# A change to a kernel

A Trainium2 kernel in Tile for eight cores. Each change is traced through the code before it is run; then its result is given, and at the end why.

## The inputs

From the reference program:

~~~python
D_MODEL = 1024
BATCH = 1
SEQ = 512
DEPTH = 1
CHUNK = 64
EPS = 1e-6
LRU_WIDTH = D_MODEL
LRU_HEADS = 8
LRU_HEAD_DIM = LRU_WIDTH // LRU_HEADS
LRU_CONV = 4
LRU_C = 8.0
CONV_WIDTH = D_MODEL
CONV_GROUPS = 8
CONV_K = 3
N_BRANCHES = 2
IN_COLS = 2 * LRU_WIDTH + 3 * CONV_WIDTH + N_BRANCHES * D_MODEL
PEER_HEADS = 8
PEER_NKEYS = 128
PEER_N = PEER_NKEYS * PEER_NKEYS
PEER_DKEY = 256
PEER_HALF = PEER_DKEY // 2
PEER_TOPK = 16
PEER_BLOCK = 128
kernel_name = "hybrid_rglru_shortconv_peer"
_drawn_inputs = setup_float32
def setup_float32(seed: int = 0) -> dict:
    key = jax.random.key(0)
    ks = jax.random.split(key, 20)
    f = jnp.float32
    L = DEPTH
    def nrm(k, shape, scale):
        return jax.random.normal(k, shape, f) * scale
    x = nrm(ks[0], (BATCH, SEQ, D_MODEL), 1.0)
    norm1_g = 1.0 + nrm(ks[1], (L, D_MODEL), 0.02)
    w_in = nrm(ks[2], (L, D_MODEL, IN_COLS), D_MODEL ** -0.5)
    conv_a_w = nrm(ks[3], (L, LRU_CONV, LRU_WIDTH), LRU_CONV ** -0.5)
    conv_a_b = nrm(ks[4], (L, LRU_WIDTH), 0.01)
    w_a = nrm(ks[5], (L, LRU_HEADS, LRU_HEAD_DIM, LRU_HEAD_DIM), LRU_HEAD_DIM ** -0.5)
    b_a = nrm(ks[6], (L, LRU_WIDTH), 0.01)
    w_x = nrm(ks[7], (L, LRU_HEADS, LRU_HEAD_DIM, LRU_HEAD_DIM), LRU_HEAD_DIM ** -0.5)
    b_x = nrm(ks[8], (L, LRU_WIDTH), 0.01)
    a_init = jax.random.uniform(ks[9], (L, LRU_WIDTH), f, 0.9, 0.999)
    sig = a_init ** (1.0 / LRU_C)
    lru_lambda = jnp.log(sig) - jnp.log1p(-sig)
    conv_b_w = nrm(ks[10], (L, CONV_K, CONV_WIDTH), CONV_K ** -0.5)
    w_out = nrm(ks[11], (L, D_MODEL, D_MODEL), D_MODEL ** -0.5)
    norm2_g = 1.0 + nrm(ks[12], (L, D_MODEL), 0.02)
    peer_wq = nrm(ks[13], (L, D_MODEL, PEER_HEADS * PEER_DKEY), D_MODEL ** -0.5)
    peer_subkeys = nrm(ks[14], (L, PEER_HEADS, 2, PEER_NKEYS, PEER_HALF), PEER_HALF ** -0.5)
    peer_u = nrm(ks[15], (L, PEER_N, D_MODEL), D_MODEL ** -0.5)
    peer_v = nrm(ks[16], (L, PEER_N, D_MODEL), PEER_HEADS ** -0.5)
    final_g = 1.0 + nrm(ks[17], (D_MODEL,), 0.02)
    return {"x": x, "norm1_g": norm1_g, "w_in": w_in, "conv_a_w": conv_a_w, "conv_a_b": conv_a_b,
            "w_a": w_a, "b_a": b_a, "w_x": w_x, "b_x": b_x, "lru_lambda": lru_lambda,
            "conv_b_w": conv_b_w, "w_out": w_out, "norm2_g": norm2_g, "peer_wq": peer_wq,
            "peer_subkeys": peer_subkeys, "peer_u": peer_u, "peer_v": peer_v, "final_g": final_g}
def setup_float32(seed=0):
    import zlib
    import numpy as np
    out = dict(_drawn_inputs(seed))
    spreads = {}
    factors = {'b_a': 51.297, 'b_x': 38.198, 'final_g': 8.238}
    for name, (base, spread) in spreads.items():
        noise = np.random.default_rng([zlib.crc32(name.encode()), seed]).standard_normal(out[name].shape)
        drawn = base * np.exp(spread * noise) if base else spread * noise
        out[name] = __import__('jax').numpy.asarray(drawn.astype(out[name].dtype))
    for name, factor in factors.items():
        out[name] = (out[name] * factor).astype(out[name].dtype)
    return out
def setup_inputs():
    return {k: jnp.asarray(v).astype(jnp.bfloat16) for k, v in setup_float32(0).items()}
~~~

## The kernel

This version passes the check below.

~~~python
from concourse import mybir
import concourse.bass as bass
from concourse.masks import make_identity
BF = mybir.dt.bfloat16
F32 = mybir.dt.float32
U32 = mybir.dt.uint32
A = mybir.AluOpType
AF = mybir.ActivationFunctionType
AX = mybir.AxisListType
GROUPS = [list(range(8))]
EPS = 1e-6
def input_shard_spec():
    a = ("core_a", "core_b", "hbm")
    return {
        "conv_a_w": (None, None, a),
        "conv_a_b": (None, a),
        "w_a": (None, a, None, None),
        "b_a": (None, a),
        "w_x": (None, a, None, None),
        "b_x": (None, a),
        "lru_lambda": (None, a),
        "conv_b_w": (None, None, a),
        "peer_wq": (None, None, a),
        "peer_subkeys": (None, a, None, None, None),
        "peer_u": (None, a, None),
        "peer_v": (None, a, None),
    }
def kernel(tc, ins, outs):
    nc = tc.nc
    pid = nc.sync.partition_id()
    out = outs[0][0]
    E = mybir.EngineType
    with tc.sbuf_pool(name="sb", bufs=1) as sb, tc.psum_pool(name="ps", bufs=1) as ps:
        mgr = [sb.tile([128, 8, 32], BF, name=f"mgr{h}") for h in range(2)]
        xall = [sb.tile([128, 8, 8, 32], BF, name=f"xall{h}") for h in range(2)]
        pk = [sb.tile([128, 96], BF, name=f"pk{h}") for h in range(2)]
        gt = [sb.tile([128, 8, 256], BF, name=f"gt{m}") for m in range(4)]
        orx = [sb.tile([64, 8, 256], BF, name=f"orx{m}") for m in range(3)]
        orl = [sb.tile([128, n], BF, name=f"orl{d}") for d, n in enumerate((512, 384, 128))]
        fin = [sb.tile([128, 1024], BF, name=f"fin{m}") for m in range(3)]
        fil = [sb.tile([128, 512], BF, name=f"fil{d}") for d in range(2)]
        shared = [t[:] for t in mgr + xall + pk + gt + orx + orl + fin + fil]
        with tc.collective(replica_groups=GROUPS, shared_outs=shared, sems=21) as cc:
            sems = list(cc.sems)
            def send(dst, src, **how):
                sem = sems.pop(0)
                inc = cc.remote_dma_broadcast_einops(dst, src, remote_sem=sem, **how)
                cc.wait_inc(sem, inc, acquire=[dst])
            K = dict(tc=tc, nc=nc, ins=ins, out=out, sb=sb, ps=ps, pid=pid, send=send, mgr=mgr,
                     xall=xall, pk=pk, gt=gt, orx=orx, orl=orl, fin=fin, fil=fil)
            with tc.manual_schedule(engines={E.PE, E.DVE, E.Activation, E.SP, E.Pool}):
                with tc.sbuf_pool(name="arena", bufs=1) as arena:
                    body(arena=arena, **K)
def rstd(nc, r, ms, nhalf, eps=EPS):
    nc.gpsimd.tensor_scalar(out=r, in0=ms, scalar1=eps, scalar2=None, op0=A.add)
    nc.gpsimd.tensor_tensor(out=r, in0=r, in1=nhalf[0 : r.shape[0], 0:1], op=A.pow)
class At:
    def __init__(self, arena, offset):
        self.arena, self.offset = arena, offset
    def tile(self, shape, dtype, name, bufs=1):
        n = {BF: 2, F32: 4, U32: 4}[dtype]
        for s in shape[1:]:
            n *= s
        n = (n + 31) // 32 * 32
        if not hasattr(self, "seen"):
            self.seen = {}
        if name not in self.seen:
            self.seen[name] = self.offset
            self.offset += n * bufs
        return self.arena.tile(shape, dtype, name=name, bufs=bufs, offset=self.seen[name])
def body(*, tc, nc, ins, out, sb, arena, ps, pid, send, mgr, xall, pk, gt, orx, orl, fin, fil):
    V, S, T, P = nc.vector, nc.scalar, nc.tensor, nc.gpsimd
    ld = nc.sync.dma_start
    a_x, a_w, a_v, ea = At(arena, 0), At(arena, 16384), At(arena, 30720), At(arena, 63488)
    def mm_tile(name="mm", bufs=4):
        return ps.tile([128, 512], F32, name=name, bufs=bufs)
    def tp_tile():
        return ps.tile([128, 8, 128], BF, name="tp", bufs=2)
    lam = ea.tile([1, 128], BF, name="lam")
    nc.scalar.dma_start(out=lam[:], in_=ins["lru_lambda"][:, :])
    a_g = At(arena, 47104)
    g1 = a_g.tile([128, 1024], BF, name="g1")
    nc.scalar.dma_start(out=g1[:], in_=ins["norm1_g"][0:1, :].broadcast_to([128, 1024]))
    rows = ea.tile([10, 128], BF, name="rows")
    nhalf = sb.tile([128, 1], F32, name="nhalf")
    P.memset(nhalf[:], -0.5)
    P.dma_start(out=rows[0:4], in_=ins["conv_a_w"][0])
    P.dma_start(out=rows[7:10], in_=ins["conv_b_w"][0])
    x = a_x.tile([128, 4, 1024], BF, name="x")
    xsrc = ins["x"][0].rearrange("(m p) d -> m p d", p=128)
    win = a_w.tile([128, 8, 7, 128], BF, name="win")
    wsrc = ins["w_in"][0].rearrange("(k p) (s c) -> s p k c", p=128, s=7)
    def ld_x(m):
        ld(out=x[:, m], in_=xsrc[m])
    def ld_w(s):
        ld(out=win[:, :, s], in_=wsrc[s][:, :, bass.ds(pid * 128, 128)])
    ld_x(0)
    ld_x(1)
    ld_w(0)
    ld_w(1)
    ld(out=rows[4:5], in_=ins["conv_a_b"][:, :])
    ld(out=rows[5:6], in_=ins["b_a"][:, :])
    ld(out=rows[6:7], in_=ins["b_x"][:, :])
    ld_x(2)
    wa = ea.tile([128, 2, 128], BF, name="wa")
    ld(out=wa[:, 0], in_=ins["w_a"][0, 0])
    ld(out=wa[:, 1], in_=ins["w_x"][0, 0])
    ld_x(3)
    for s in (4, 2, 3, 5, 6):
        ld_w(s)
    xo = ea.tile([64, 1024], BF, name="xo")
    for m in range(4):
        ld(out=xo[m * 16 : m * 16 + 16], in_=ins["x"][0][bass.ds(pid * 16 + m * 128, 16), :])
    g2T = sb.tile([128, 4, 2], BF, name="g2T")
    g2src = ins["norm2_g"][0].rearrange("(b k j r) -> b j k r", b=4, k=4, r=2)
    for b in range(4):
        nc.gpsimd.dma_start(out=g2T[b * 32 : b * 32 + 32], in_=g2src[b])
    wop = a_v.tile([128, 8, 4, 128, 2], BF, name="wop")
    wo_src = ins["w_out"][0].rearrange("(k p) d -> p k d", p=128)
    a_wo = At(arena, 0), At(arena, 55296)
    wout = []
    for q in range(4):
        wout.append(a_wo[q // 2].tile([128, 2, 1024], BF, name=f"wout{q // 2}", bufs=2))
        ld(out=wout[q][:], in_=wo_src[:, 2 * q : 2 * q + 2])
    usrc = ins["peer_u"][0].rearrange("(n i) (b c) -> b i n c", i=32, b=4)
    ur = {}
    def ld_u(e):
        ur[e] = a_v.tile([128, 8, 256], BF, name="ur", bufs=4)
        for b in range(4):
            ld(out=ur[e][b * 32 : b * 32 + 32], in_=usrc[b][:, 8 * e : 8 * e + 8])
    wq = sb.tile([128, 8, 256], BF, name="wq")
    sk = ea.tile([128, 2, 128], BF, name="sk")
    seen = sb.tile([1, 8], BF, name="seen")
    def hold(ap):
        ld(out=seen[:], in_=ap)
    ident = sb.tile([128, 128], BF, name="ident")
    make_identity(nc, ident[:])
    onesb = sb.tile([128, 128], BF, name="onesb")
    V.memset(onesb[:], 1.0)
    onesf = sb.tile([32, 128], F32, name="onesf")
    V.memset(onesf[:], 1.0)
    xap = ea.tile([128, 515], BF, name="xap")
    V.memset(xap[:, 0:3], 0.0)
    cvp = ea.tile([128, 514], BF, name="cvp")
    V.memset(cvp[:, 0:2], 0.0)
    wt = mm_tile("va", 2)
    def warm_up(n):
        for _ in range(n):
            T.matmul(wt[:, 0:128], lhsT=onesb[:], rhs=onesb[:], start=True, stop=True)
    warm_up(18)
    lt = mm_tile()
    T.matmul(lt[:, 0:1], lhsT=lam[:], rhs=onesb[0:1, 0:1], start=True, stop=True)
    sp = ea.tile([128, 1], F32, name="sp")
    S.activation(sp[:], lt[:, 0:1], AF.Softplus, scale=-1.0)
    c4 = ea.tile([128, 1], F32, name="c4")
    V.tensor_scalar(out=c4[:], in0=sp[:], scalar1=-4.0, scalar2=None, op0=A.mult)
    warm_up(28)
    warm = ea.tile([128, 1], F32, name="warm")
    ss = ea.tile([128, 4], F32, name="ss")
    mse = ea.tile([128, 4], F32, name="mse")
    xT = a_x.tile([128, 8, 512], BF, name="xT")
    junk = a_g.tile([128, 1024], BF, name="junk")
    xn, r1 = {}, {}
    def squares(m):
        S.activation(junk[:], x[:, m], AF.Square, scale=1.0 / 32, accum_out=ss[:, m : m + 1])
        r1[m] = mse[:, m : m + 1]
        rstd(nc, r1[m], ss[:, m : m + 1], nhalf)
    def gain(m):
        xn[m] = ea.tile([128, 1024], BF, name="xn", bufs=2)
        V.tensor_tensor(out=xn[m][:], in0=x[:, m], in1=g1[:], op=A.mult)
    def scale(m):
        for d in (0, 512):
            V.tensor_scalar(out=xn[m][:, d : d + 512], in0=xn[m][:, d : d + 512],
                            scalar1=r1[m], scalar2=None, op0=A.mult)
    flipped = {}
    def flip(m, eng):
        tp = flipped[m] = tp_tile()
        for k in range(8):
            T.transpose(tp[:, k], xn[m][:, k * 128 : k * 128 + 128], ident[:])
        if eng is not None:
            flip_out(m, eng)
    def flip_half(m, d, eng):
        dst = xT[:, d : d + 4, m * 128 : m * 128 + 128]
        (V.tensor_copy if eng is V else S.copy)(dst, flipped[m][:, d : d + 4])
    def flip_out(m, eng):
        flip_half(m, 0, eng)
        flip_half(m, 4, eng)
    def proj(s, h, acc):
        for k in range(8):
            T.matmul(acc, lhsT=win[:, k, s], rhs=xT[:, k, h * 256 : h * 256 + 256], start=k == 0,
                     stop=k == 7)
    def f32t(name):
        return ea.tile([128, 256], F32, name=name, bufs=1)
    def bft(name):
        return ea.tile([128, 256], BF, name=name, bufs=1)
    vec = sb.tile([128, 10], F32, name="vec")
    hb = ea.tile([128, 2], F32, name="hb")
    dg = ea.tile([128, 7, 128], BF, name="dg")
    def diag(*cols):
        for q, col in cols:
            V.tensor_scalar(out=dg[:, q], in0=ident[:], scalar1=vec[:, col : col + 1],
                            scalar2=None, op0=A.mult)
    def vectors():
        vt = tp_tile()
        T.transpose(vt[:, 0, 0:10], rows[:], ident[0:10, 0:10])
        V.tensor_copy(vec[:], vt[:, 0, 0:10])
        diag((0, 0), (1, 1), (2, 2), (3, 3))
        P.tensor_scalar(out=hb[:], in0=vec[:, 5:7], scalar1=0.5, scalar2=None, op0=A.mult)
    hh = ea.tile([128, 512], F32, name="hh")
    W = [dict() for _ in range(2)]
    def lru_conv(h):
        w, c = W[h], h * 256
        acc = mm_tile()
        for q in range(4):
            T.matmul(acc[:, 0:256], lhsT=dg[:, q], rhs=xap[:, c + q : c + q + 256], start=q == 0,
                     stop=q == 3)
        w["xc"] = bft(f"xc{h}")
        S.activation(w["xc"][:], acc[:, 0:256], AF.Identity, bias=vec[:, 4:5])
    def lru_gates(h):
        lru_gates_mm(h)
        lru_gates_dve(h)
    def lru_gates_mm(h):
        w = W[h]
        acc = mm_tile()
        for q in range(2):
            T.matmul(acc[:, q * 256 : q * 256 + 256], lhsT=wa[:, q], rhs=w["xc"][:], start=True,
                     stop=True)
        w["tr"], w["ti"] = f32t(f"tr{h}"), f32t(f"ti{h}")
        S.activation(w["tr"][:], acc[:, 0:256], AF.Tanh, scale=0.5, bias=hb[:, 0:1])
        w["tl"], w["al"] = f32t(f"tl{h}"), f32t(f"al{h}")
        S.activation(w["tl"][:], w["tr"][:], AF.Tanh, scale=c4[:], bias=c4[:])
        S.activation(w["al"][:], w["tr"][:], AF.Exp, scale=c4[:], bias=c4[:])
        S.activation(w["ti"][:], acc[:, 256:512], AF.Tanh, scale=0.5, bias=hb[:, 1:2])
    def lru_gates_dve(h):
        w = W[h]
        w["a2"] = f32t(f"a2{h}")
        V.tensor_tensor(out=w["a2"][:], in0=w["al"][:], in1=w["al"][:], op=A.mult)
        V.scalar_tensor_tensor(out=w["a2"][:], in0=w["a2"][:], scalar=1.0, in1=w["tl"][:],
                               op0=A.add, op1=A.mult)
        w["ix"] = f32t(f"ix{h}")
        V.scalar_tensor_tensor(out=w["ix"][:], in0=w["ti"][:], scalar=1.0, in1=w["xc"][:],
                               op0=A.add, op1=A.mult)
    def lru_root(h):
        w = W[h]
        w["sq"] = f32t(f"sq{h}")
        S.activation(w["sq"][:], w["a2"][:], AF.Sqrt, scale=-1.0)
    def lru_scan(h):
        w, c = W[h], h * 256
        V.scalar_tensor_tensor(out=w["ix"][:], in0=w["sq"][:], scalar=0.25, in1=w["ix"][:],
                               op0=A.mult, op1=A.mult)
        V.tensor_tensor_scan(hh[:, c : c + 256], w["al"][:], w["ix"][:],
                             0.0 if h == 0 else hh[:, c - 1 : c], A.mult, A.add)
    pga = ps.tile([128, 512], F32, name="va", bufs=2)
    def gate_in(h):
        w, c = W[h], h * 256
        proj(1, h, pga[:, c : c + 256])
    def gate_poly(h):
        w, c = W[h], h * 256
        w["g3"], w["th"], w["ga"] = f32t(f"g3{h}"), f32t(f"th{h}"), f32t(f"ga{h}")
        V.tensor_copy(w["ga"][:], pga[:, c : c + 256])
        V.tensor_tensor(out=w["g3"][:], in0=w["ga"][:], in1=w["ga"][:], op=A.mult)
        V.tensor_scalar(out=w["g3"][:], in0=w["g3"][:], scalar1=0.044715, scalar2=1.0, op0=A.mult,
                        op1=A.add)
        V.tensor_tensor(out=w["g3"][:], in0=w["g3"][:], in1=w["ga"][:], op=A.mult)
    def gate_tanh(h):
        w = W[h]
        S.activation(w["th"][:], w["g3"][:], AF.Tanh, scale=0.7978845608028654)
    def gate_out(h):
        w = W[h]
        V.scalar_tensor_tensor(out=w["g3"][:], in0=w["th"][:], scalar=1.0, in1=w["ga"][:],
                               op0=A.add, op1=A.mult)
    def xa_in(h):
        acc = mm_tile()
        proj(0, h, acc[:, 0:256])
        S.copy(xap[:, 3 + h * 256 : 259 + h * 256], acc[:, 0:256])
    def cv_in(h):
        cv_in_c(h)
        cv_in_v(h)
    def cv_in_c(h):
        w, c = W[h], h * 256
        acc = mm_tile()
        proj(4, h, acc[:, 0:256])
        w["cb"] = bft(f"cb{h}")
        S.copy(w["cb"][:], acc[:, 0:256])
    def cv_in_v(h):
        w, c = W[h], h * 256
        acc = mm_tile()
        proj(2, h, acc[:, 0:256])
        V.tensor_tensor(out=cvp[:, 2 + c : 258 + c], in0=acc[:, 0:256], in1=w["cb"][:], op=A.mult)
    def cv_conv(h):
        w, c = W[h], h * 256
        w["py"] = mm_tile("va", 2) if h == 0 else mm_tile()
        for q in range(3):
            T.matmul(w["py"][:, 0:256], lhsT=dg[:, 4 + q], rhs=cvp[:, c + q : c + q + 256],
                     start=q == 0, stop=q == 2)
    def cv_out(h):
        w = W[h]
        acc = mm_tile()
        proj(3, h, acc[:, 0:256])
        w["bb"] = bft(f"bb{h}")
        S.copy(w["bb"][:], acc[:, 0:256])
        w["yb"] = f32t(f"yb{h}")
    def cv_mul(h):
        w = W[h]
        V.tensor_tensor(out=w["yb"][:], in0=w["py"][:, 0:256], in1=w["bb"][:], op=A.mult)
    def sig(h, s):
        w = W[h]
        acc = mm_tile()
        proj(s, h, acc[:, 0:256])
        w[s] = f32t(f"sg{s}{h}")
        S.activation(w[s][:], acc[:, 0:256], AF.Tanh, scale=0.5)
    def merge_a(h):
        w = W[h]
        V.scalar_tensor_tensor(out=w["g3"][:], in0=w[5][:], scalar=1.0, in1=w["g3"][:], op0=A.add,
                               op1=A.mult)
    def merge_h(h):
        w, c = W[h], h * 256
        V.tensor_tensor(out=w["g3"][:], in0=w["g3"][:], in1=hh[:, c : c + 256], op=A.mult)
    def merge(h):
        w, c = W[h], h * 256
        V.scalar_tensor_tensor(out=w["yb"][:], in0=w[6][:], scalar=1.0, in1=w["yb"][:], op0=A.add,
                               op1=A.mult)
        mg = ea.tile([128, 8, 32], BF, name="mg", bufs=2)
        V.tensor_tensor(out=mg[:].rearrange("p s (m i) -> p m s i", m=2),
                        in0=w["g3"][:].rearrange("p (m s i) -> p m s i", m=2, s=8),
                        in1=w["yb"][:].rearrange("p (m s i) -> p m s i", m=2, s=8), op=A.add)
        send(mgr[h][:], mg[:], rearrange="R p S f -> S p R f")
        hold(mg[0:1, 0, 0:8])
    uT = sb.tile([128, 4, 16, 128, 2], BF, name="uT")
    def uflip(e):
        src = ur[e // 2][:, e % 2 * 4 : e % 2 * 4 + 4].rearrange("p n c -> p (n c)").bitcast(U32)
        V.transpose(
            out=uT[:, :, e].rearrange("p k n r -> p k (n r)").bitcast(U32).rearrange(
                "p k (n i) -> p k n i", i=32),
            in_=src.rearrange("p (n k j) -> p k n j", n=4, k=4))
    skT = sb.tile([128, 2, 128], BF, name="skT")
    def kflip():
        tp = tp_tile()
        for hf in range(2):
            T.transpose(tp[:, hf], sk[:, hf], ident[:])
        V.tensor_copy(skT[:], tp[:, 0:2])
    xoT = ea.tile([128, 8, 64], BF, name="xoT")
    def oflip():
        tp = tp_tile()
        for k in range(8):
            for b in range(4):
                c = b * 256 + k // 2 * 64 + k % 2
                T.transpose(tp[b * 32 : b * 32 + 32, k, 0:64], xo[:, c : c + 63 : 2],
                            ident[0:64, 0:64])
        S.copy(xoT[:], tp[:, :, 0:64])
    hh2 = [sb.tile([128, 8, 32], BF, name=f"hh2{h}") for h in range(2)]
    g2b = g2T[:].rearrange("p k r -> p (k r)").unsqueeze(2).broadcast_to([128, 8, 32])
    def wo_mm(h):
        w = W[h]
        acc = mm_tile()
        w["wo"] = acc[:, 0:256].rearrange("p (k t) -> p k t", t=32)
        for r in range(8):
            for k in range(8):
                T.matmul(w["wo"][:, k], lhsT=wop[:, r, k // 2, :, k % 2], rhs=mgr[h][:, r],
                         start=(r, k) == (0, 0), stop=r == 7, skip_group_check=True)
    def wo_order(eng, r):
        eng.tensor_copy(wop[:, r].rearrange("p k (b j) r -> p k b (j r)", b=4),
                        wout[r // 2][:, r % 2].rearrange("p (b k c) -> p k b c", b=4, k=4))
    a_ns = At(arena, 0), At(arena, 8192)
    def norm2(h):
        w = W[h]
        hT = a_ns[h].tile([128, 8, 32], F32, name=f"hT{h}")
        V.scalar_tensor_tensor(out=hT[:], in0=w["wo"], scalar=0.5,
                               in1=xoT[:, :, h * 32 : h * 32 + 32], op0=A.mult, op1=A.add)
        hsq = a_ns[h].tile([128, 8, 32], BF, name=f"hsq{h}")
        V.tensor_tensor(out=hsq[:], in0=hT[:], in1=hT[:], op=A.mult)
        hg = a_ns[h].tile([128, 8, 32], F32, name=f"hg{h}")
        V.tensor_tensor(out=hg[:], in0=hT[:], in1=g2b, op=A.mult)
        w["hT"], w["hsq"], w["hg"] = hT, hsq, hg
    def norm2_sum(h, inside):
        w = W[h]
        hT, hsq = w["hT"], w["hsq"]
        sm = mm_tile()
        for k in range(8):
            T.matmul(sm[0:32, 0:1], lhsT=hsq[:, k], rhs=onesb[:, 0:1], start=k == 0, stop=k == 7)
        ms2 = a_ns[h].tile([32, 2], F32, name=f"ms2{h}")
        V.tensor_scalar(out=ms2[:, 0:1], in0=sm[0:32, 0:1], scalar1=1.0 / 1024, scalar2=None,
                        op0=A.mult)
        r2 = ms2[:, 1:2]
        rstd(nc, r2, ms2[:, 0:1], nhalf)
        inside()
        dr = a_ns[h].tile([32, 32], F32, name=f"dr{h}")
        V.tensor_scalar(out=dr[:], in0=ident[0:32, 0:32], scalar1=r2, scalar2=None,
                        op0=A.mult)
        w["dr"] = dr
    def norm2_out(h):
        w = W[h]
        hT, hg, dr = w["hT"], w["hg"], w["dr"]
        bc = mm_tile()
        T.matmul(bc[:, 0:32], lhsT=onesf[:], rhs=dr[:], start=True, stop=True)
        xs = a_ns[h].tile([128, 8, 32], BF, name=f"xs{h}")
        V.tensor_tensor(out=xs[:], in0=hg[:],
                        in1=bc[:, 0:32].unsqueeze(1).broadcast_to([128, 8, 32]), op=A.mult)
        send(xall[h][:].rearrange("p r k f -> p r (k f)"), xs[:].rearrange("p k f -> p (k f)"),
             repeat="R p f -> S p R f")
        hold(xs[0:1, 0, 0:8])
        P.tensor_copy(hh2[h][:], hT[:])
    qT = [sb.tile([128, 2, 2, 128], BF, name=f"qT{h}") for h in range(2)]
    def query(h):
        acc = mm_tile()
        for hf in range(2):
            o = acc[:, hf * 256 : hf * 256 + 256]
            for k in range(8):
                T.matmul(o, lhsT=wq[:, k, hf * 128 : hf * 128 + 128], rhs=xall[h][:, :, k, :],
                         start=k == 0, stop=k == 7)
        for hf in range(2):
            o = acc[:, hf * 256 : hf * 256 + 256]
            S.copy(qT[h][:, hf].rearrange("p m (r i) -> p m r i", i=16),
                   o.rearrange("p (r m i) -> p m r i", r=8, m=2))
    def scores(h):
        sc = mm_tile()[:].rearrange("p (m f n) -> p m f n", m=2, f=2)
        for m in range(2):
            for hf in range(2):
                T.matmul(sc[:, m, hf], lhsT=qT[h][:, hf, m], rhs=skT[:, hf], start=True, stop=True)
        return sc
    a_k = At(arena, 16384)
    def best16(rows):
        for s, t, x, rest in rows:
            V.max(t[:, 0:8], s)
        for s, t, x, rest in rows:
            V.match_replace(rest[:], t[:, 0:8], s, -3.0e38)
        for s, t, x, rest in rows:
            V.max_index(x[:, 0:8], t[:, 0:8], s)
        for s, t, x, rest in rows:
            V.max(t[:, 8:16], rest[:])
        for s, t, x, rest in rows:
            V.max_index(x[:, 8:16], t[:, 8:16], rest[:])
    def topk(h, sc):
        top = sb.tile([128, 2, 2, 16], F32, name="top", bufs=2)
        idx = sb.tile([128, 2, 2, 16], U32, name="idx", bufs=2)
        rows = [(sc[:, m, f], top[:, m, f], idx[:, m, f],
                 a_k.tile([128, 128], F32, name=f"rest{m}{f}")) for m in range(2)
                for f in range(2)]
        best16(rows)
        return top, idx
    SLOTS = (0, 0, 1, 16), (16, 1, 3, 8), (40, 4, 4, 4), (56, 8, 8, 1)
    first = sb.tile([128, 16, 16], BF, name="first")
    dd = sb.tile([128, 2, 2, 16], BF, name="dd")
    idp = sb.tile([128, 2, 17], BF, name="idp")
    def slot_tables():
        last = 0
        for lo, a0, na, nb in SLOTS:
            P.iota(first[:, a0 : a0 + na], [[nb, na], [0, 16]], base=lo, channel_multiplier=0,
                   allow_small_or_imprecise_dtypes=True)
            P.memset(dd[:, :, 1, a0 : a0 + 1], float(lo - last))
            if na > 1:
                P.memset(dd[:, :, 1, a0 + 1 : a0 + na], float(nb))
            last = lo + (na - 1) * nb
        P.memset(idp[:, :, 0:1], 0.0)
    def topk_pairs(top, idx):
        cand = sb.tile([128, 2, 64], F32, name="cand", bufs=1)
        for lo, a0, na, nb in SLOTS:
            sh = [128, 2, na, nb]
            V.tensor_tensor(
                out=cand[:, :, lo : lo + na * nb].rearrange("p m (a b) -> p m a b", b=nb),
                in0=top[:, :, 0, a0 : a0 + na].unsqueeze(3).broadcast_to(sh),
                in1=top[:, :, 1, 0:nb].unsqueeze(2).broadcast_to(sh), op=A.add)
        best = sb.tile([128, 2, 16], F32, name="best", bufs=1)
        pos = sb.tile([128, 2, 16], U32, name="pos", bufs=1)
        best16([(cand[:, m], best[:, m], pos[:, m],
                 a_k.tile([128, 128], F32, name=f"rest{m}0")[:, 0:64]) for m in range(2)])
        sh = [128, 2, 16]
        dl = sb.tile(sh, F32, name="dl", bufs=1)
        V.tensor_tensor(out=dl[:], in0=best[:], in1=best[:, :, 0:1].broadcast_to(sh),
                        op=A.subtract)
        th = sb.tile(sh, F32, name="th", bufs=1)
        return dict(dl=dl, th=th, pos=pos, idx=idx)
    def topk_exp(w):
        S.activation(w["th"][:], w["dl"][:], AF.Tanh, scale=0.5)
    def topk_codes(w):
        sh, pos, idx, th = [128, 2, 16], w["pos"], w["idx"], w["th"]
        ijg = sb.tile([128, 2, 3, 16], BF, name="ijg", bufs=2)
        V.tensor_copy(idp[:, :, 1:17], idx[:, :, 0])
        ib = sb.tile(sh, BF, name="ib", bufs=1)
        V.tensor_copy(ib[:], idx[:, :, 1])
        posb = sb.tile(sh, BF, name="posb", bufs=1)
        V.tensor_copy(posb[:], pos[:])
        V.tensor_tensor(out=dd[:, :, 0], in0=idp[:, :, 1:17], in1=idp[:, :, 0:16], op=A.subtract)
        ge = a_k.tile([128, 2, 16, 16], BF, name="ge")
        prd = a_k.tile([128, 2, 2, 16, 16], BF, name="prd")
        V.tensor_tensor(out=ge[:], in0=posb[:].unsqueeze(2).broadcast_to([128, 2, 16, 16]),
                        in1=first[:].unsqueeze(1).broadcast_to([128, 2, 16, 16]), op=A.is_ge)
        for m in range(2):
            V.tensor_tensor(out=prd[:, m], in0=ge[:, m].unsqueeze(1).broadcast_to([128, 2, 16, 16]),
                            in1=dd[:, m].unsqueeze(3).broadcast_to([128, 2, 16, 16]), op=A.mult)
        ab = sb.tile([128, 2, 2, 16], F32, name="ab", bufs=1)
        V.tensor_reduce(out=ab[:].rearrange("p m c k -> p (m c) k"),
                        in_=prd[:].rearrange("p m c a k -> p (m c) k a"), axis=AX.X, op=A.add)
        V.tensor_tensor(out=posb[:], in0=posb[:], in1=ab[:, :, 1], op=A.subtract)
        V.tensor_copy(ijg[:, :, 0], ab[:, :, 0])
        V.tensor_tensor(out=ge[:], in0=posb[:].unsqueeze(2).broadcast_to([128, 2, 16, 16]),
                        in1=iot[:, 0:16].unsqueeze(1).broadcast_to([128, 2, 16, 16]),
                        op=A.is_equal)
        V.tensor_tensor(out=ge[:], in0=ge[:], in1=ib[:].unsqueeze(3).broadcast_to([128, 2, 16, 16]),
                        op=A.mult)
        with nc.allow_low_precision(reason="one index below 128"):
            V.tensor_reduce(out=ijg[:, :, 1], in_=ge[:].rearrange("p m b k -> p m k b"), axis=AX.X,
                            op=A.add)
        den = sb.tile(sh, F32, name="den", bufs=1)
        V.tensor_scalar(out=den[:], in0=th[:], scalar1=-1.0, scalar2=1.0, op0=A.mult, op1=A.add)
        rden = sb.tile(sh, F32, name="rden", bufs=1)
        V.reciprocal(rden[:], den[:])
        ex = sb.tile(sh, F32, name="ex", bufs=1)
        V.scalar_tensor_tensor(out=ex[:], in0=th[:], scalar=1.0, in1=rden[:], op0=A.add,
                               op1=A.mult)
        zz = sb.tile([128, 2], F32, name="zz", bufs=1)
        V.tensor_reduce(out=zz[:], in_=ex[:], axis=AX.X, op=A.add)
        rz = sb.tile([128, 2], F32, name="rz", bufs=1)
        V.reciprocal(rz[:], zz[:])
        V.tensor_tensor(out=ijg[:, :, 2], in0=ex[:], in1=rz[:].unsqueeze(2).broadcast_to(sh),
                        op=A.mult)
        return ijg
    def picks(h, ijg):
        tq = tp_tile()
        for m in range(2):
            T.transpose(tq[0:48, m], ijg[:, m].rearrange("p c k -> p (c k)"), ident[:])
        psd = sb.tile([48, 8, 2, 16], BF, name="psd", bufs=2)
        S.copy(psd[:].rearrange("p s m i -> p m s i"),
               tq[0:48, 0:2].rearrange("p m (s i) -> p m s i", i=16))
        if h == 0:
            hold(psd[0:1, 0, 0, 0:8])
        send(pk[h][:], psd[:].rearrange("p s m i -> p s (m i)"),
             rearrange="R (c k) S f -> S (R k) (c f)", sizes={"c": 3})
    la = At(arena, 63488)
    onehot = {}
    def gates(m):
        ijg = pk[m // 2][:].rearrange("p (c m i) -> p c m i", m=2, c=3)[:, :, m % 2]
        bc = lambda c: ijg[:, c].unsqueeze(1).broadcast_to([128, 128, 16])
        oa = la.tile([128, 128, 16], BF, name="oa", bufs=2)
        ob = la.tile([128, 128, 16], BF, name="ob", bufs=2)
        V.tensor_tensor(out=ob[:], in0=iot[:], in1=bc(1), op=A.is_equal)
        V.tensor_tensor(out=oa[:], in0=iot[:], in1=bc(0), op=A.is_equal)
        (P if m % 2 else V).tensor_tensor(out=oa[:], in0=oa[:], in1=bc(2), op=A.mult)
        onehot[m] = oa, ob
    gss = {}
    def gmat(m, qs=range(4)):
        oa, ob = onehot[m]
        if m not in gss:
            gss[m] = la.tile([128, 8, 16, 16], BF, name="gs", bufs=2)
        gs = gss[m]
        for q in qs:
            gp = mm_tile()[:].rearrange("p (t i) -> p t i", t=4)
            for t in range(4):
                T.matmul(gp[:, t], lhsT=ob[:, :, 4 * q + t], rhs=oa[:, :, 4 * q + t],
                         start=True, stop=True)
            S.copy(gs[:, :, :, 4 * q : 4 * q + 4].rearrange("p s i t -> p t (s i)"), gp)
        if qs[-1] == 3:
            send(gt[m][:], gs[:].rearrange("p s i t -> p s (i t)"),
                 rearrange="R p S f -> S p R f")
    act = [At(arena, 8192 * h).tile([128, 16, 256], BF, name=f"act{h}") for h in range(2)]
    def ublock(h, e):
        acc = mm_tile()
        for q in range(2):
            for k in range(8):
                T.matmul(acc[:, q * 256 : q * 256 + 256], lhsT=uT[:, k // 2, e + q, :, k % 2],
                         rhs=xall[h][:, :, k, :], start=k == 0, stop=k == 7)
        S.activation(act[h][:, e : e + 2].rearrange("p e t -> p (e t)"), acc[:],
                     AF.Gelu_apprx_tanh)
    hps = {}
    def gated(m):
        hp = la.tile([128, 16, 128], BF, name="hp", bufs=3)
        V.tensor_tensor(
            out=hp[:].rearrange("p e (r i) -> p e r i", i=16),
            in0=act[m // 2][:].rearrange("p e (r m i) -> p e r m i", r=8, m=2)[:, :, :, m % 2],
            in1=gt[m][:].rearrange("p r (e i) -> p e r i", i=16), op=A.mult)
        hps[m] = hp
    def vblock(m, inside):
        hp = hps[m]
        os = la.tile([128, 1024], BF, name="os", bufs=2)
        acc = [mm_tile("va", 2) if m % 2 == 0 else mm_tile() for _ in range(2)]
        for e in range(16):
            for d in range(2):
                T.matmul(acc[d][:], lhsT=hp[:, e], rhs=v[e // 8][:, e % 8, d * 512 : d * 512 + 512],
                         start=e == 0, stop=e == 15)
            inside(e)
        S.copy(os[:, 0:512], acc[0][:])
        V.tensor_copy(os[:, 512:1024], acc[1][:])
        send(orx[m][:], os[:], rearrange="R (S i) (c f) -> S (c i) R f", sizes={"c": 4})
    PARTS = (0, 512), (512, 384), (896, 128)
    def vblock_last(m, inside):
        hp = hps[m]
        os = la.tile([128, 1024], BF, name="os", bufs=2)
        for d, (c, n) in enumerate(PARTS):
            acc = mm_tile()
            for e in range(16):
                T.matmul(acc[:, 0:n], lhsT=hp[:, e], rhs=v[e // 8][:, e % 8, c : c + n],
                         start=e == 0, stop=e == 15)
                inside(d, e)
            S.copy(os[:, c : c + n], acc[:, 0:n])
            send(orl[d][:], os[:, c : c + n], rearrange="R (S i) f -> S (R i) f")
        hold(os[0:1, 1016:1024])
    ys = {}
    a_y = At(arena, 16384)
    def resid(m, d):
        if m not in ys:
            ys[m] = [mm_tile() for _ in range(2)]
        c = m % 2 * 16
        for k in range(8):
            o = ys[m][d][0:16].rearrange("p (b k j r) -> p k r b j", b=2, k=4, r=2)[:, k // 2, k % 2]
            T.matmul(o, lhsT=hh2[m // 2][:, k, c : c + 16],
                     rhs=ident[:, d * 64 : d * 64 + 64], start=k == 0, stop=False,
                     skip_group_check=True)
    fin_t = {}
    def fin_sum(m, d):
        if d == 0:
            fin_t[m] = (a_y.tile([16, 1024], BF, name="yo"), a_y.tile([16, 1024], F32, name="yg"),
                        la.tile([16, 5], F32, name="s3"), a_y.tile([16, 512], BF, name="yj"))
        yo, yg, s3, yj = fin_t[m]
        c, n = PARTS[d]
        y = ys[m][c // 512][0:16, c % 512 : c % 512 + n]
        T.matmul(y, lhsT=sel[:], rhs=orl[d][:], start=False, stop=True, skip_group_check=True)
        S.activation(yj[:, 0:n], y, AF.Square, scale=1.0 / 32, accum_out=s3[:, d : d + 1])
        V.tensor_tensor(out=yg[:, c : c + n], in0=y, in1=gf[:, c : c + n], op=A.mult)
        if d == 1:
            P.tensor_scalar(out=s3[:, 3:4], in0=s3[:, 0:1], scalar1=s3[:, 1:2], scalar2=EPS,
                            op0=A.add, op1=A.add)
    def fin_out(m):
        yo, yg, s3, yj = fin_t[m]
        r3 = s3[:, 4:5]
        S.activation(r3, s3[:, 2:3], AF.Sqrt, bias=s3[:, 3:4])
        V.reciprocal(r3, r3)
        for a, b in (0, 512), (512, 640):
            V.tensor_scalar(out=yo[:, a:b], in0=yg[:, a:b], scalar1=r3, scalar2=None, op0=A.mult)
        S.activation(yo[:, 640:1024], yg[:, 640:1024], AF.Copy, scale=r3)
        for d in range(2):
            send(fil[d][:], yo[:, d * 512 : d * 512 + 512], repeat="R i f -> S (R i) f")
        for d in range(2):
            ld(out=out[m * 128 : m * 128 + 128, d * 512 : d * 512 + 512], in_=fil[d][:])
    hr = {}
    dummy = sb.tile([16, 1], F32, name="dummy")
    def hflip(h):
        ht = la.tile([128, 256], BF, name="ht", bufs=2)
        V.transpose(out=ht[:].rearrange("p (k j r) -> p k r j", k=4, r=2),
                    in_=hh2[h][:].rearrange("p (k r) t -> p k r t", r=2))
        for m in range(2 * h, 2 * h + 2):
            if m < 3:
                hr[m] = la.tile([64, 256], BF, name="hr", bufs=3)
                for c in range(4):
                    r = c * 32 + m % 2 * 16
                    ld(out=hr[m][c * 16 : c * 16 + 16], in_=ht[r : r + 16])
    def row_sum(m):
        y = a_y.tile([64, 256], F32, name="ry", bufs=2)
        V.tensor_reduce(out=y[:], in_=orx[m][:].rearrange("p r f -> p f r"), axis=AX.X, op=A.add)
        V.tensor_tensor(out=y[:], in0=y[:], in1=hr[m][:], op=A.add)
        yj = a_y.tile([64, 256], BF, name="rj", bufs=2)
        sq = la.tile([64, 3], F32, name="rsq", bufs=2)
        S.activation(yj[:], y[:], AF.Square, scale=1.0 / 32, accum_out=sq[:, 0:1])
        V.tensor_tensor(out=y[:], in0=y[:], in1=gfc[:], op=A.mult)
        fin_t[m] = y, sq
    def row_out(m):
        y, sq = fin_t[m]
        o = mm_tile()
        T.matmul(o[0:64, 0:1], lhsT=selc[:], rhs=sq[:, 0:1], start=True, stop=True)
        V.tensor_scalar(out=sq[:, 1:2], in0=o[0:64, 0:1], scalar1=EPS, scalar2=None, op0=A.add)
        P.tensor_tensor(out=sq[:, 2:3], in0=sq[:, 1:2], in1=nhalf[0:64], op=A.pow)
        yo = a_y.tile([64, 256], BF, name="ro", bufs=2)
        V.tensor_scalar(out=yo[:], in0=y[:], scalar1=sq[:, 2:3], scalar2=None, op0=A.mult)
        send(fin[m][:], yo[:], repeat="R (c i) f -> S (R i) (c f)", sizes={"c": 4})
        if m < 2:
            store(m)
    def store(m):
        ld(out=out[m * 128 : m * 128 + 128, :], in_=fin[m][:])
    squares(0)
    squares(1)
    S.activation(warm[:], sp[:], AF.Exp, scale=-1.0)
    gain(0)
    gain(1)
    scale(0)
    flip(0, None)
    scale(1)
    flip(1, None)
    for m in range(2):
        flip_half(m, 0, V)
        flip_half(m, 4, S)
    squares(2)
    xa_in(0)
    gain(2)
    vectors()
    gate_in(0)
    squares(3)
    scale(2)
    lru_conv(0)
    flip(2, None)
    gain(3)
    diag((4, 7), (5, 8), (6, 9))
    lru_gates_mm(0)
    iot = sb.tile([128, 128, 16], BF, name="iot")
    scale(3)
    P.iota(iot[:], [[1, 128], [0, 16]], base=0, channel_multiplier=0,
           allow_small_or_imprecise_dtypes=True)
    cv_in_c(0)
    gate_poly(0)
    gate_tanh(0)
    flip(3, None)
    lru_gates_dve(0)
    cv_in_v(0)
    flip_out(2, V)
    lru_root(0)
    cv_out(0)
    cv_conv(0)
    lru_scan(0)
    gate_out(0)
    flip_out(3, V)
    cv_mul(0)
    sig(0, 5)
    merge_a(0)
    merge_h(0)
    sig(0, 6)
    merge(0)
    xa_in(1)
    for r in range(4):
        wo_order(P, r)
    ld_u(0)
    ld_u(1)
    wqsrc = ins["peer_wq"][0].rearrange("(b k j r) c -> b j k (r c)", b=4, k=4, r=2)
    for b in range(4):
        ld(out=wq[b * 32 : b * 32 + 32].rearrange("p (k r) c -> p k (r c)", r=2), in_=wqsrc[b])
    ld(out=sk[:], in_=ins["peer_subkeys"][0, 0].rearrange("h n k -> n h k"))
    ld_u(2)
    ld_u(3)
    slot_tables()
    gate_in(1)
    gate_poly(1)
    lru_conv(1)
    cv_in_c(1)
    oflip()
    for r in range(4, 6):
        wo_order(V, r)
    cv_in_v(1)
    for r in range(6, 8):
        wo_order(V, r)
    wo_mm(0)
    norm2(0)
    lru_gates_mm(1)
    cv_out(1)
    norm2_sum(0, lambda: uflip(0))
    gate_tanh(1)
    cv_conv(1)
    sig(1, 5)
    uflip(1)
    norm2_out(0)
    lru_gates_dve(1)
    lru_root(1)
    sig(1, 6)
    kflip()
    uflip(2)
    query(0)
    lru_scan(1)
    gate_out(1)
    merge_a(1)
    merge_h(1)
    cv_mul(1)
    merge(1)
    uflip(3)
    sc0 = scores(0)
    ublock(0, 0)
    uflip(4)
    uflip(5)
    t0 = topk(0, sc0)
    ld_u(4)
    ld_u(5)
    ublock(0, 2)
    wo_mm(1)
    norm2(1)
    uflip(6)
    uflip(7)
    ublock(0, 4)
    w0 = topk_pairs(*t0)
    ld_u(6)
    ld_u(7)
    norm2_sum(1, lambda: uflip(8))
    ublock(0, 6)
    norm2_out(1)
    uflip(9)
    uflip(10)
    uflip(11)
    sel = sb.tile([128, 16], BF, name="sel")
    with nc.allow_low_precision(reason="0/1 sums are exact"):
        V.tensor_reduce(out=sel[:], in_=ident[:].rearrange("p (r i) -> p i r", i=16),
                        axis=AX.X, op=A.add)
    selc = sb.tile([64, 64], F32, name="selc")
    V.tensor_copy(selc[:].rearrange("p (c i) -> p c i", c=4),
                  sel[0:64].unsqueeze(1).broadcast_to([64, 4, 16]))
    ublock(0, 8)
    for e in range(12, 16):
        uflip(e)
    topk_exp(w0)
    v = [At(arena, 30720 + 16384 * n).tile([128, 8, 1024], BF, name=f"v{n}") for n in range(2)]
    vsrc = ins["peer_v"][0].rearrange("(e j) d -> j e d", j=128)
    def ld_v(e):
        ld(out=v[e // 8][:, e % 8 : e % 8 + 2], in_=vsrc[:, e : e + 2])
    hold(uT[0:1, 0, 15, 0:4].rearrange("p a b -> p (a b)"))
    for e in range(0, 8, 2):
        ld_v(e)
    ijg0 = topk_codes(w0)
    ublock(0, 10)
    query(1)
    sc1 = scores(1)
    t1 = topk(1, sc1)
    ublock(0, 12)
    w1 = topk_pairs(*t1)
    ublock(0, 14)
    picks(0, ijg0)
    topk_exp(w1)
    ijg1 = topk_codes(w1)
    for e in range(8, 16, 2):
        ld_v(e)
    gf = a_y.tile([16, 1024], BF, name="gf")
    ld(out=gf[:], in_=ins["final_g"][:].rearrange("(o d) -> o d", o=1).broadcast_to([16, 1024]))
    gfc = a_y.tile([64, 256], BF, name="gfc")
    for c in range(4):
        ld(out=gfc[c * 16 : c * 16 + 16],
           in_=ins["final_g"][c * 256 : c * 256 + 256].rearrange("(o d) -> o d", o=1).broadcast_to(
               [16, 256]))
    for p in range(8):
        ublock(1, 2 * p)
        if p == 0:
            gates(0)
            gates(1)
        if p == 2:
            picks(1, ijg1)
        if p == 3:
            hflip(0)
            hflip(1)
        if p >= 4:
            gmat(p // 2 - 2, range(p % 2 * 2, p % 2 * 2 + 2))
    gates(2)
    gated(0)
    gates(3)
    gated(1)
    def under_gates(e):
        if 4 <= e < 8:
            gmat(2, range(e - 4, e - 3))
        if e >= 12:
            gmat(3, range(e - 12, e - 11))
    vblock(0, under_gates)
    gated(2)
    def under_rows(m):
        def inside(e):
            if e == 3:
                row_sum(m)
            if e == 13:
                row_out(m)
        return inside
    vblock(1, under_rows(0))
    gated(3)
    vblock(2, under_rows(1))
    def under(d, e):
        if (d, e) == (0, 3):
            row_sum(2)
        if (d, e) == (1, 7):
            row_out(2)
        if (d, e) == (1, 8):
            S.activation(dummy[:], nhalf[0:16], AF.Sqrt, scale=-1.0)
        if (d, e) == (2, 8):
            resid(3, 0)
    vblock_last(3, under)
    store(2)
    fin_sum(3, 0)
    resid(3, 1)
    fin_sum(3, 1)
    fin_sum(3, 2)
    fin_out(3)
~~~

## The check

Each version is built for the chip and then run in the instruction-level simulator with its race detector on. The run must end, and the outputs must be finite and agree with the reference within bounds. A version can fail by a data race, a semaphore race, a deadlock, NaN or inf, wrong values, a read of memory that it has not written, or a refusal by the build. The simulator fills memory that was never written with NaN and refuses most reads of bytes that still belong to an earlier tile. Tile gives a tile its slot at its first write; tiles of one tag take their slots in the order in which the code first writes them, while other ready work may be reordered; a deadlock over slots is found when the kernel is built. The race detector takes semaphore waits and drains, with what follows from them, as order. Queue order serves between TensorE's matmuls and transposes, except in the row-tile case below; on another engine it does not order a compute instruction's write after an earlier compute instruction's read, whatever the distance. It also counts as data races, when nothing orders them, two engines on one PSUM bank and 32-partition quadrant, reads included; two matmuls from different row tiles of one tiling mode into one bank and quadrant; and two Pool instructions in which different Q7 cores both read or both write the same 16 partitions, the cores being counted from each operand's start partition. A wait on an engine's compute instruction covers its earlier compute instructions. Most reads of SBUF or PSUM bytes last written under another tensor's name are refused, padding included.

## Change 1, to the kernel above

~~~diff
--- before.py
+++ after.py
@@ -112,9 +112,6 @@
     for m in range(4):
         ld(out=xo[m * 16 : m * 16 + 16], in_=ins["x"][0][bass.ds(pid * 16 + m * 128, 16), :])
     g2T = sb.tile([128, 4, 2], BF, name="g2T")
-    g2src = ins["norm2_g"][0].rearrange("(b k j r) -> b j k r", b=4, k=4, r=2)
-    for b in range(4):
-        nc.gpsimd.dma_start(out=g2T[b * 32 : b * 32 + 32], in_=g2src[b])
     wop = a_v.tile([128, 8, 4, 128, 2], BF, name="wop")
     wo_src = ins["w_out"][0].rearrange("(k p) d -> p k d", p=128)
     a_wo = At(arena, 0), At(arena, 55296)
@@ -125,7 +122,7 @@
     usrc = ins["peer_u"][0].rearrange("(n i) (b c) -> b i n c", i=32, b=4)
     ur = {}
     def ld_u(e):
-        ur[e] = a_v.tile([128, 8, 256], BF, name="ur", bufs=4)
+        ur[e] = At(arena, 47104 + e % 4 * 4096).tile([128, 8, 256], BF, name=f"ur{e % 4}")
         for b in range(4):
             ld(out=ur[e][b * 32 : b * 32 + 32], in_=usrc[b][:, 8 * e : 8 * e + 8])
     wq = sb.tile([128, 8, 256], BF, name="wq")
@@ -445,7 +442,7 @@
     def slot_tables():
         last = 0
         for lo, a0, na, nb in SLOTS:
-            P.iota(first[:, a0 : a0 + na], [[nb, na], [0, 16]], base=lo, channel_multiplier=0,
+            P.iota(first[:, :, a0 : a0 + na], [[0, 16], [nb, na]], base=lo, channel_multiplier=0,
                    allow_small_or_imprecise_dtypes=True)
             P.memset(dd[:, :, 1, a0 : a0 + 1], float(lo - last))
             if na > 1:
@@ -483,14 +480,14 @@
         V.tensor_tensor(out=dd[:, :, 0], in0=idp[:, :, 1:17], in1=idp[:, :, 0:16], op=A.subtract)
         ge = a_k.tile([128, 2, 16, 16], BF, name="ge")
         prd = a_k.tile([128, 2, 2, 16, 16], BF, name="prd")
-        V.tensor_tensor(out=ge[:], in0=posb[:].unsqueeze(2).broadcast_to([128, 2, 16, 16]),
+        V.tensor_tensor(out=ge[:], in0=posb[:].unsqueeze(3).broadcast_to([128, 2, 16, 16]),
                         in1=first[:].unsqueeze(1).broadcast_to([128, 2, 16, 16]), op=A.is_ge)
         for m in range(2):
             V.tensor_tensor(out=prd[:, m], in0=ge[:, m].unsqueeze(1).broadcast_to([128, 2, 16, 16]),
-                            in1=dd[:, m].unsqueeze(3).broadcast_to([128, 2, 16, 16]), op=A.mult)
+                            in1=dd[:, m].unsqueeze(2).broadcast_to([128, 2, 16, 16]), op=A.mult)
         ab = sb.tile([128, 2, 2, 16], F32, name="ab", bufs=1)
         V.tensor_reduce(out=ab[:].rearrange("p m c k -> p (m c) k"),
-                        in_=prd[:].rearrange("p m c a k -> p (m c) k a"), axis=AX.X, op=A.add)
+                        in_=prd[:].rearrange("p m c k a -> p (m c) k a"), axis=AX.X, op=A.add)
         V.tensor_tensor(out=posb[:], in0=posb[:], in1=ab[:, :, 1], op=A.subtract)
         V.tensor_copy(ijg[:, :, 0], ab[:, :, 0])
         V.tensor_tensor(out=ge[:], in0=posb[:].unsqueeze(2).broadcast_to([128, 2, 16, 16]),
@@ -535,7 +532,7 @@
         ob = la.tile([128, 128, 16], BF, name="ob", bufs=2)
         V.tensor_tensor(out=ob[:], in0=iot[:], in1=bc(1), op=A.is_equal)
         V.tensor_tensor(out=oa[:], in0=iot[:], in1=bc(0), op=A.is_equal)
-        (P if m % 2 else V).tensor_tensor(out=oa[:], in0=oa[:], in1=bc(2), op=A.mult)
+        P.tensor_tensor(out=oa[:], in0=oa[:], in1=bc(2), op=A.mult)
         onehot[m] = oa, ob
     gss = {}
     def gmat(m, qs=range(4)):
@@ -713,6 +710,9 @@
     sig(0, 6)
     merge(0)
     xa_in(1)
+    g2src = ins["norm2_g"][0].rearrange("(b k j r) -> b j k r", b=4, k=4, r=2)
+    for b in range(4):
+        nc.gpsimd.dma_start(out=g2T[b * 32 : b * 32 + 32], in_=g2src[b])
     for r in range(4):
         wo_order(P, r)
     ld_u(0)
@@ -734,6 +734,13 @@
     cv_in_v(1)
     for r in range(6, 8):
         wo_order(V, r)
+    sel = sb.tile([128, 16], BF, name="sel")
+    with nc.allow_low_precision(reason="0/1 sums are exact"):
+        V.tensor_reduce(out=sel[:], in_=ident[:].rearrange("p (r i) -> p i r", i=16),
+                        axis=AX.X, op=A.add)
+    selc = sb.tile([64, 64], F32, name="selc")
+    V.tensor_copy(selc[:].rearrange("p (c i) -> p c i", c=4),
+                  sel[0:64].unsqueeze(1).broadcast_to([64, 4, 16]))
     wo_mm(0)
     norm2(0)
     lru_gates_mm(1)
@@ -757,8 +764,8 @@
     cv_mul(1)
     merge(1)
     uflip(3)
+    ublock(0, 0)
     sc0 = scores(0)
-    ublock(0, 0)
     uflip(4)
     uflip(5)
     t0 = topk(0, sc0)
@@ -766,50 +773,42 @@
     ld_u(5)
     ublock(0, 2)
     wo_mm(1)
-    norm2(1)
     uflip(6)
     uflip(7)
-    ublock(0, 4)
-    w0 = topk_pairs(*t0)
+    norm2(1)
     ld_u(6)
     ld_u(7)
+    ublock(0, 4)
     norm2_sum(1, lambda: uflip(8))
+    uflip(9)
     ublock(0, 6)
     norm2_out(1)
-    uflip(9)
-    uflip(10)
-    uflip(11)
-    sel = sb.tile([128, 16], BF, name="sel")
-    with nc.allow_low_precision(reason="0/1 sums are exact"):
-        V.tensor_reduce(out=sel[:], in_=ident[:].rearrange("p (r i) -> p i r", i=16),
-                        axis=AX.X, op=A.add)
-    selc = sb.tile([64, 64], F32, name="selc")
-    V.tensor_copy(selc[:].rearrange("p (c i) -> p c i", c=4),
-                  sel[0:64].unsqueeze(1).broadcast_to([64, 4, 16]))
+    for e in range(10, 16):
+        uflip(e)
     ublock(0, 8)
-    for e in range(12, 16):
-        uflip(e)
+    w0 = topk_pairs(*t0)
     topk_exp(w0)
     v = [At(arena, 30720 + 16384 * n).tile([128, 8, 1024], BF, name=f"v{n}") for n in range(2)]
     vsrc = ins["peer_v"][0].rearrange("(e j) d -> j e d", j=128)
     def ld_v(e):
         ld(out=v[e // 8][:, e % 8 : e % 8 + 2], in_=vsrc[:, e : e + 2])
-    hold(uT[0:1, 0, 15, 0:4].rearrange("p a b -> p (a b)"))
     for e in range(0, 8, 2):
         ld_v(e)
     ijg0 = topk_codes(w0)
     ublock(0, 10)
     query(1)
+    ublock(0, 12)
     sc1 = scores(1)
     t1 = topk(1, sc1)
-    ublock(0, 12)
-    w1 = topk_pairs(*t1)
     ublock(0, 14)
     picks(0, ijg0)
+    for e in range(8, 16, 2):
+        ld_v(e)
+    gates(0)
+    w1 = topk_pairs(*t1)
+    gates(1)
     topk_exp(w1)
     ijg1 = topk_codes(w1)
-    for e in range(8, 16, 2):
-        ld_v(e)
     gf = a_y.tile([16, 1024], BF, name="gf")
     ld(out=gf[:], in_=ins["final_g"][:].rearrange("(o d) -> o d", o=1).broadcast_to([16, 1024]))
     gfc = a_y.tile([64, 256], BF, name="gfc")
@@ -817,33 +816,31 @@
         ld(out=gfc[c * 16 : c * 16 + 16],
            in_=ins["final_g"][c * 256 : c * 256 + 256].rearrange("(o d) -> o d", o=1).broadcast_to(
                [16, 256]))
+    hflip(0)
+    hflip(1)
+    gated(0)
     for p in range(8):
         ublock(1, 2 * p)
-        if p == 0:
-            gates(0)
-            gates(1)
-        if p == 2:
+        if p in (5, 6):
+            gmat(0, range(2 * p - 10, 2 * p - 8))
+    def under_gates(e):
+        if e == 0:
             picks(1, ijg1)
-        if p == 3:
-            hflip(0)
-            hflip(1)
-        if p >= 4:
-            gmat(p // 2 - 2, range(p % 2 * 2, p % 2 * 2 + 2))
-    gates(2)
-    gated(0)
-    gates(3)
-    gated(1)
-    def under_gates(e):
-        if 4 <= e < 8:
-            gmat(2, range(e - 4, e - 3))
+            gates(2)
+            gated(1)
+            gates(3)
+        if 2 <= e < 6:
+            gmat(1, range(e - 2, e - 1))
         if e >= 12:
-            gmat(3, range(e - 12, e - 11))
+            gmat(2, range(e - 12, e - 11))
     vblock(0, under_gates)
     gated(2)
     def under_rows(m):
         def inside(e):
             if e == 3:
                 row_sum(m)
+            if m == 0 and 6 <= e < 10:
+                gmat(3, range(e - 6, e - 5))
             if e == 13:
                 row_out(m)
         return inside
~~~

### Trace

1. The hunks, in the diff's order.
 - (a) The `g2T` DMAs leave the head of the Pool queue and reappear after `xa_in(1)`.
 - (b) `ur` changes from one tag with four slots to tags `ur0`..`ur3` at 47104 + 4096·(e%4).
 - (c) `first` is filled transposed; `ge` and `prd` become k-major, a-minor, and the reduce view changes.
 - (d) The `oa` multiply in `gates` always runs on Pool.
 - (e) `sel`/`selc` move ahead of `wo_mm(0)`.
 - (f) `ublock(0, 0)` moves ahead of `scores(0)`; `uflip`, `norm2(1)`, `ld_u` and `topk_pairs` are reordered; the `hold(uT...)` goes.
 - (g) `gates(0)`, `gates(1)` and the late `ld_v` calls move before `ijg1`; `ublock(0, 12)` moves.
 - (h) `hflip(0)`, `hflip(1)` and `gated(0)` move ahead of the `ublock(1, ..)` loop; `gmat(0)` goes to p = 5, 6.
 - (i) `under_gates` and `under_rows` take over `picks(1)`, `gates(2)`, `gated(1)`, `gates(3)` and `gmat(1)`..`gmat(3)`.

2. (a) Is `g2T` read before it is loaded? `g2b` is only a view when defined; its first data read is `hg` in `norm2(0)`, after the four new DMAs, which cover partitions 0-127. This closes.

3. (b) Do the places move? `wop` is 8·4·128·2·2 = 16384 bytes, so the old `ur` ring began at 30720 + 16384 = 47104. One slot is 8·256·2 = 4096 bytes, so the four end at 63488, as before. `ld_u(4)` reuses `ur0`, whose readers `uflip(0)` and `uflip(1)` precede it. `ld_u(6)` reuses `ur2` after `uflip(4)` and `uflip(5)`; `ld_u(7)` reuses `ur3` after `uflip(6)` and `uflip(7)`. Each reuse has its readers earlier in the code, so Tile's tracked accesses supply the wait.

4. (c) Do the axes agree? `first[:, :, a0:a0+na]` is [128, 16, na] with pattern [[0, 16], [nb, na]], so entry (k, a) is the start of row a. For SLOTS 1 the entries at a = 1..3 are 16, 24, 32 for every k. `posb.unsqueeze(3)` varies by k, so `ge[m, k, a]` is pos_k >= start_a. `dd[:, m]` is [128, 2, 16]; `unsqueeze(2)` gives (c, 1, a), which meets `prd[m, c, k, a]`. The view `(m c) k a` with axis X sums a. The later `ge` uses the (b, k) form with `iot`, and its lines are unchanged. The arithmetic is equal.

5. (d) Pool reads and writes SBUF only here: `oa` and `pk` are SBUF tiles. Input and output start at partition 0, so each Q7 core keeps its own 16 partitions. Its successor is `gmat` on TensorE, which Tile makes wait. Legal.

6. (e) `ident` is written by `make_identity` far earlier, and `sel`/`selc` are read only near the end. Closed.

7. (f) Does every `ublock(0, e)` find its `uT` planes? `ublock(0, 4)` needs planes 4, 5; `ublock(0, 6)` needs 6, 7; `ublock(0, 8)` needs 8 (inside `norm2_sum(1)`) and 9 (right after). Planes 10-15 follow before `ublock(0, 8)`. The removed `hold` read `uT` on the SP queue; v0 lies over `wop` (30720..47104), whose last reader `wo_mm(1)` is earlier, and v1 over `ur`, whose last `uflip(15)` is earlier. Those waits come from the overlapping tiles, not from `hold`. `norm2(1)` still reads `w["wo"]` before the following mm tiles. No fault.

8. (g) `gates(0)` and `gates(1)` read `pk[0]`, sent by `picks(0)` just before. `oa`/`ob` at 63488 lie over `ea`, whose late readers (`mg`, `xoT`) finish with `merge(1)` and `norm2(1)`, both earlier. Closed.

9. (i) Can `gates(3)` obtain a slot? `oa` has two. `gates(2)` takes the one of `onehot[0]`, whose `gmat(0)` ended at p = 6. `gates(3)`, at e = 0, needs the slot of `onehot[1]`, read by `gmat(1)` at e = 2..5, later in the code. VectorE waits there for TensorE; TensorE's way to `gmat(1)` needs hp 0, `ijg1` and `onehot[1]`, all produced earlier on VectorE and Pool, while the gs copies are on ScalarE. No cycle appears.

10. (h) Who writes `gt[0]` before `gated(0)` reads it? The read is `in1=gt[m][:].rearrange("p r (e i) -> p e r i", i=16)` with m = 0. The only writer is `send(gt[m][:], ...)` in `gmat`, under `if qs[-1] == 3`. The loop calls `gmat(0, range(2 * p - 10, 2 * p - 8))`: p = 0 nothing; p = 5 range(0, 2), last 1, no send; p = 6 range(2, 4), last 3, send; p = 7 nothing. `gated(0)` stands before p = 0. Previously it stood after the loop, whose p = 5 trip sent `gt[0]`.

11. Could the acquire still hold the read back? `cc.wait_inc(sem, inc, acquire=[dst])` is issued inside that same `send`, so it too follows `gated(0)`. Dependencies follow traced accesses: at `gated(0)` no traced send has filled the tile, and the later send can only be ordered behind this read. `gt[0]` is its own tile of 8·256·2 = 4096 bytes, and no memset or load fills it. The multiply therefore reads bytes never written.

12. The same holds for m = 1: `gated(1)` runs at e == 0 of `vblock(0)`, while `gmat(1, range(e - 2, e - 1))` reaches q = 3 and sends only at e = 5. For m = 2 the send comes at e = 15 of `vblock(0)`, before `gated(2)`; for m = 3 at e = 9 of `vblock(1)`, before `gated(3)`. Two of four reads are early.

13. A further consequence is that peers' arrivals into `gt[0]` are no longer ordered against the local read, a possible race. The unwritten read is certain on every schedule and comes first; if not refused it would carry NaN into hp 0 and the output. The forecast is a read of unwritten memory at `gated(0)`.

Verdict before the run: it reads memory that it has not written, or goes out of bounds (chance of passing: 3 in 100).

### Result

The version read memory that it had not written, or went out of bounds.

~~~text
concourse.bass_interp.WorkerFailure: Worker process crashed during simulation: 1 (exit code 1), 2 (exit code 1), 3 (exit code 1), 4 (exit code 1), 5 (exit code 1), 6 (exit code 1), 7 (exit code 1), 8 (exit code 1)
Worker 1 raised RuntimeError: Attempt to read data for sbuf tensor gt0_108 (id: 12) accessed memory that's uninitialized
(The other workers' errors are in this exception's `raised`, and on stderr.)
~~~

## Trying a fix

Steps 10 and 11 found this fault: the message's `gt0_108` (id 12) is `gt[0]`, read by `gated(0)`; all eight workers, 1 to 8, exit alike. Step 12 names the same slip for `gt[1]`. Each `gated(m)` has to follow the `gmat(m)` call that sends.

~~~diff
--- before.py
+++ after.py
@@ -819,17 +819,18 @@
     hflip(0)
     hflip(1)
-    gated(0)
     for p in range(8):
         ublock(1, 2 * p)
         if p in (5, 6):
             gmat(0, range(2 * p - 10, 2 * p - 8))
+    gated(0)
     def under_gates(e):
         if e == 0:
             picks(1, ijg1)
             gates(2)
-            gated(1)
             gates(3)
         if 2 <= e < 6:
             gmat(1, range(e - 2, e - 1))
+        if e == 6:
+            gated(1)
         if e >= 12:
             gmat(2, range(e - 12, e - 11))
~~~

`gated(0)` now follows the send at p = 6 and `gated(1)` the send at e = 5, so both reads wait for their announced counts. `gs` now takes its offset before `hp`, with an unchanged total. VectorE still waits in `gates(3)` for `gmat(1)`, but those matmuls need nothing later on VectorE. The main risk is a second fault in the change's reordering that the early read hid, since no run has gone past it; none is visible in the code. Chance of passing: 86 in 100.

The patched version passed the check.

The run confirms that both reads are in order after their sends; the patched version was not run on a chip. It does not test the two moves apart, so neither is proven alone. The patch cures the fault: both reads now wait for arrivals. It gives up the early places of `gated(0)`, ahead of the loop, and of `gated(1)`, at e = 0. `gated(0)` could also stand inside the loop, after the `gmat` call at p = 6.

## Why change 1 failed

The wait declared by `cc.wait_inc(sem, inc, acquire=[dst])` holds this core's later accesses of the buffer, not earlier ones, so a read traced before the `send` waits for no arrival. Before the change, both reads stood after the loop that sent their buffers, so the declared waits held them.

A chip would be harmed: nothing would make the multiply wait for the PE's gate products from any core, so `hp` could be formed from whatever bytes SBUF held (not run on a chip).

The trace in hindsight. Step 10 decided it, with step 11 supplying why the acquire does not help. Step 9 stands: the failing version was built, where a deadlock over slots would have been found, and the patched version keeps that slot order, `gates(3)` at e = 0 ahead of the `gmat(1)` that frees `onehot[1]`, and passed. The second early read, in step 12, was not reached by the first run; the patched version no longer has it. Step 13's race was not reported.

To carry over. When a read of a buffer that peers fill is moved earlier, find the `send` whose `acquire` names that buffer and run the loop's guards to see on which trip it is issued; only reads after it wait.
